# A change to a kernel

A Trainium2 kernel in raw Bass. Each change is traced through the code before it is run; then its result is given, and at the end why.

## The inputs

From the reference program:

~~~python
D_MODEL = 1024
BATCH = 1
SEQ = 256
DEPTH = 2
DEC_BATCH = 8
DEC_SEQ = 16
PAST_LEN = 128
CHUNK = 64
N_META = 16
MIX_WIDTH = D_MODEL
ATTN_WIDTH = MIX_WIDTH // 2
POOL_WIDTH = MIX_WIDTH - ATTN_WIDTH
HEAD_DIM = 64
N_HEADS = ATTN_WIDTH // (2 * HEAD_DIM)
POOL_WINDOWS = (2, 4, 8, 16)
N_POOL_GROUPS = len(POOL_WINDOWS)
POOL_GROUP_WIDTH = POOL_WIDTH // N_POOL_GROUPS
POOL_STATE = max(POOL_WINDOWS) - 1
IN_COLS = 3 * ATTN_WIDTH + POOL_WIDTH
N_EXPERTS = 16
N_EXPERT_GROUPS = 4
EXPERTS_PER_GROUP = N_EXPERTS // N_EXPERT_GROUPS
TOP_K = 2
D_EXPERT = D_MODEL // 2
Q_BLOCK = 128
ALPHA = (2 * DEPTH) ** 0.25
BETA = (8 * DEPTH) ** -0.25
LN_EPS = 1e-5
kernel_name = 'hybrid_stream_diffattn_pool_grouped_moe'
_drawn_inputs = setup_inputs
def setup_inputs(seed: int = 0) -> dict:
    key = jax.random.key(seed)
    ks = jax.random.split(key, 24)
    f32 = jnp.float32
    def nrm(k, shape, scale):
        return jax.random.normal(k, shape, f32) * scale
    v_col_scale = jnp.ones((IN_COLS,), f32).at[2 * ATTN_WIDTH:3 * ATTN_WIDTH].set(BETA)
    return {
        'x_prompt': nrm(ks[0], (BATCH, SEQ, D_MODEL), 1.0),
        'x_sample': nrm(ks[1], (DEC_BATCH, DEC_SEQ, D_MODEL), 1.0),
        'cache_k': nrm(ks[2], (DEPTH, DEC_BATCH, PAST_LEN, N_HEADS, 2 * HEAD_DIM), 1.0),
        'cache_v': nrm(ks[3], (DEPTH, DEC_BATCH, PAST_LEN, N_HEADS, 2 * HEAD_DIM), BETA),
        'state_pool': nrm(ks[4], (DEPTH, DEC_BATCH, POOL_STATE, POOL_WIDTH), 1.0),
        'meta_tokens': nrm(ks[5], (N_META, D_MODEL), 1.0),
        'ln_in_g': 1.0 + nrm(ks[6], (D_MODEL,), 0.05),
        'ln_in_b': nrm(ks[7], (D_MODEL,), 0.02),
        'w_in': nrm(ks[8], (DEPTH, D_MODEL, IN_COLS), D_MODEL ** -0.5) * v_col_scale,
        'lambda_qk': nrm(ks[9], (DEPTH, 4, HEAD_DIM), 0.1),
        'subln_w': 1.0 + nrm(ks[10], (DEPTH, 2 * HEAD_DIM), 0.05),
        'w_pool': nrm(ks[11], (DEPTH, N_POOL_GROUPS, POOL_GROUP_WIDTH, POOL_GROUP_WIDTH), POOL_GROUP_WIDTH ** -0.5),
        'pool_scale': 1.0 + nrm(ks[12], (DEPTH, POOL_WIDTH), 0.1),
        'w_out': nrm(ks[13], (DEPTH, MIX_WIDTH, D_MODEL), MIX_WIDTH ** -0.5 * BETA),
        'ln1_g': 1.0 + nrm(ks[14], (DEPTH, D_MODEL), 0.05),
        'ln1_b': nrm(ks[15], (DEPTH, D_MODEL), 0.02),
        'router_w': nrm(ks[16], (D_MODEL, N_EXPERTS), D_MODEL ** -0.5),
        'router_b': nrm(ks[17], (N_EXPERTS,), 0.01),
        'w_gate': nrm(ks[18], (DEPTH, N_EXPERTS, D_MODEL, D_EXPERT), D_MODEL ** -0.5),
        'w_up': nrm(ks[19], (DEPTH, N_EXPERTS, D_MODEL, D_EXPERT), D_MODEL ** -0.5),
        'w_down': nrm(ks[20], (DEPTH, N_EXPERTS, D_EXPERT, D_MODEL), D_EXPERT ** -0.5 * BETA),
        'ln2_g': 1.0 + nrm(ks[21], (DEPTH, D_MODEL), 0.05),
        'ln2_b': nrm(ks[22], (DEPTH, D_MODEL), 0.02),
    }
def setup_inputs(seed=0):
    import zlib
    import numpy as np
    out = dict(_drawn_inputs(seed))
    spreads = {}
    factors = {}
    for name, (base, spread) in spreads.items():
        noise = np.random.default_rng([zlib.crc32(name.encode()), seed]).standard_normal(out[name].shape)
        drawn = base * np.exp(spread * noise) if base else spread * noise
        out[name] = __import__('jax').numpy.asarray(drawn.astype(out[name].dtype))
    for name, factor in factors.items():
        out[name] = (out[name] * factor).astype(out[name].dtype)
    return out
~~~

## The kernel

This version passes the check below. Parts that the changes do not touch are left out, as marked.

~~~python
from contextlib import ExitStack
import numpy as np
import concourse.bass as bass
from concourse import mybir
F32 = mybir.dt.float32
F32R = mybir.dt.float32r
I32 = mybir.dt.int32
U32 = mybir.dt.uint32
ALU = mybir.AluOpType
ACT = mybir.ActivationFunctionType
X = mybir.AxisListType.X
DEPTH, D, NMETA, SEQ, DB, DS, PAST = 2, 1024, 16, 256, 8, 16, 128
P = 128
KT = D // P
# ... lines 15 to 20 stand in the diff
NE, NG, EPG = 16, 4, 4
DE = 512
ALPHA = float((2 * DEPTH) ** 0.25)
EPS = 1e-5
STATE = 15
WINDOWS = (2, 4, 8, 16)
SLOTS = 6
CH = 4096
GROUP = (3, 2, 1, 0)
# ... lines 30 to 36 left out
NORMS = 4
C_ID, C_LN, C_HALF, C_EARLY = 0, 128, 128 + 16 * NORMS, 130 + 16 * NORMS
C_TRI = C_EARLY
# ... lines 40 to 42 left out
C_SUB, C_SCALE, C_RW, C_RB, C_END = (C_POOL + n for n in (64, 66, 74, 202, 218))
def columns(v):
    return v.reshape(-1, P).T
def table(inputs):
# ... lines 47 to 53 left out
    scale = np.asarray(inputs["pool_scale"]).reshape(DEPTH, NG, P)[:, list(GROUP)]
# ... lines 55 to 86 left out
def tiles_of(l):
    return range(4) if l + 1 < DEPTH else range(3)
# ... lines 89 to 101 left out
CHUNK_ORDER = [m for j in range(-1, 11) for m in CHUNKS_AT[j]]
# ... lines 103 to 126 left out
def program(nc, t, o):
    ctx = ExitStack()
    with ctx:
        start = {}
        def sb(name, shape, dt=F32):
            out = ctx.enter_context(nc.sbuf_tensor(name, shape, dt))
            start[name] = nc.sbuf_base - 4 * int(np.prod(shape[1:]))
            return out
        def rounded(name, base, first, n):
            return nc.alloc_sbuf_tensor_at(name, [P, n], F32R, offset=start[base] + 4 * first)
        def sem(name):
            return ctx.enter_context(nc.semaphore(name))
# ... lines 139 to 145 stand in the diff
        N = sb("N", [P, 4885])
        DD = sb("DD", [P, 4 * NTOK])
        qz = sb("qz", [P, HEADS, DB // 2, 2, 2 * DS])
        wpool = sb("wpool", [P, 4, P])
        cols = sb("cols", [P, DEPTH])
        lam = sb("lam", [P, 8])
        stats = sb("stats", [P, 4, 16])
        gates = sb("gates", [P, 4, 2])
        idx = sb("idx", [P, 2, NE], U32)
        more_rounds = sb("more_rounds", [1, 1], I32)
        ident, tri, ones = (CT[:, c:c + P] for c in (C_ID, C_TRI, C_ONE))
# ... lines 157 to 165 left out
        V = M[:, 4416:6464].rearrange("p (t n) -> p t n", t=4)
# ... lines 167 to 196 left out
        seat0 = N[:, 788:1300].rearrange("p (t s) -> p t s", t=4)
        where8 = sb("where8", [P, 8], U32)
        rwg, rwb = sb("rwg", [P, KT, NE]), sb("rwb", [P, KT, NE])
        rw_sum, rw_all = sb("rw_sum", [P, 2, NE]), sb("rw_all", [P, 2, NE])
        offset, lgt, mean_rstd = sb("offset", [P, NE]), sb("lgt", [P, NE]), sb("mean_rstd", [P, 4])
        rw = CT[:, C_RW:C_RW + KT * NE].rearrange("p (k e) -> p k e", k=KT)
        rb_ = CT[:, C_RB:C_RB + NE]
        xg = [M[:, 1024 * i:1024 * i + 1024] for i in range(2)]
        x_hi = [rounded(f"x_hi{i}", "M", 2048 + 1024 * i, 1024) for i in range(2)]
        x_lo = [rounded("x_lo0", "N", 3840, 1024), rounded("x_lo1", "DD", 0, 1024)]
        w_hi = [rounded(f"w_hi{i}", buf, at, SUB) for i, (buf, at) in
# ... lines 208 to 215 stand in the diff
        XOhi = rounded("XOhi", "FT", 0, KT * NTOK)[:, :].rearrange("p (k n) -> p k n", k=KT)
        OTlo = rounded("OTlo", "M", 2048, HEADS * NTOK)[:, :].rearrange("p (k n) -> p k n", k=HEADS)
        D4lo = rounded("D4lo", "DD", 0, 4 * NTOK)[:, :].rearrange("p (k n) -> p k n", k=4)
        h_hi, h_lo = rounded("h_hi", "M", 6656, 512), rounded("h_lo", "DD", 1024, 512)
        h_hi_end, h_lo_end = rounded("h_hi_end", "M", 2048, 512), rounded("h_lo_end", "M", 2560, 512)
        ob = [M[:, 4096 + 1024 * i:5120 + 1024 * i] for i in range(2)]
        hid = M[:, 6144:6656]
        gb = M[:, 4160:6208].rearrange("p (k n) -> p k n", k=2)
        gb_two = M[:, 0:2048].rearrange("p (k n) -> p k n", k=2)
        END = DEPTH - 1
        seat_gate = N[:, 400:416]
        at_two = N[:, 416:432].rearrange("p (t k e) -> p t k e", t=4, k=2)
        at_end = N[:, 432:440].rearrange("p (t e) -> p t e", t=4)
        spread = rounded("spread", "N", 440, 2 * NTOK)[:, :].rearrange("p (e n) -> p e n", e=2)
        seat_end = [N[:, 1300 + 512 * e:1812 + 512 * e].rearrange("p (t s) -> p t s", t=4) for e in range(2)]
# ... lines 231 to 234 left out
        TURN_BANKS = [(4, 7), (2, 3), (5, 6), (1, 1)]
# ... lines 236 to 246 left out
        early_in, consts_in, lq_in, gb_in = sem("early_in"), sem("consts_in"), sem("lq_in"), sem("gb_in")
# ... lines 248 to 251 left out
        ln_var, ln_rstd, z_done, h_done = sem("ln_var"), sem("ln_rstd"), sem("z_done"), sem("h_done")
# ... lines 253 to 256 left out
        ft_lo = [sem(f"ft_lo{l}") for l in range(DEPTH)]
        proj_ps, proj_sb, qz_done = sem("proj_ps"), sem("proj_sb"), sem("qz_done")
# ... lines 259 to 280 left out
        h_scaled, mean_done = sem("h_scaled"), sem("mean_done")
        zeros_set, ys_zero = sem("zeros_set"), sem("ys_zero")
        share_ps, share_in = sem("share_ps"), sem("share_in")
        end_hi, h_turned, first_kept = sem("end_hi"), sem("h_turned"), sem("first_kept")
        half_end, end_lo = sem("half_end"), sem("end_lo")
        y_in = [sem(f"y_in{i}") for i in range(4)]
        comb = sem("combined")
        y_out = sem("y_out")
        rank_moved = sem("rank_moved")
        last_mean = sem("last_mean")
        seat0_done, shared = sem("seat0_done"), sem("shared")
        xt_half_ps, xt_half_hi, xt_half_lo = sem("xt_half_ps"), sem("xt_half_hi"), sem("xt_half_lo")
# ... lines 293 to 298 stand in the diff
        OUT_SLOT = (0, 2)
        DENSE = [2, 1, 2, 1, 0, 0]
        def dense_use(s, l, rb):
            return DENSE[s] * l + PAIRS * rb
        def round_use(s, l, rb, r):
            return DENSE[s] * (l + 1) + PAIRS * (rb + r)
        def w_chunk(m):
            h, c = m // 4, m % 4
            lo = w_lo[:, h * CH:(h + 1) * CH]
            return (a.rearrange("p (k n) -> p k n", k=KT)[:, :, c * P:(c + 1) * P] for a in (ring[:, h, :], lo))
        def first_column(l, m):
            return NMETA if m % 4 == Q_ and l + 1 == DEPTH else 0
        def wp(n):
            return wp_hi[n % 4][:, :].rearrange("p (k e) -> p k e", k=KT)
# ... lines 313 to 328 left out
        def xo(what):
            k, c = XO[what]
            hi = XOq[:, k, c] if what == "heads01" else XOhi[:, k, c]
# ... lines 332 to 335 left out
        def xo_rows(k, j):
            c = slice(TC[j], TC[j] + TN[j])
            lo = OTlo[:, k, c] if k < HEADS else D4lo[:, k - HEADS, c]
# ... lines 339 to 343 left out
        def order(q):
            return (0, 1, 3, 2) if q == 0 else tuple(tiles_of((q - 1) // 2))
        def ln_count(q, n):
            return sum(len(order(p)) for p in range(q)) + n + 1
# ... lines 348 to 352 left out
        LN2 = [2, 4]
        TURNED = [0, 4, 8, 8]
        DVE_TURNS = 4
        def sum_count(l, n):
            return sum(len(order(LN2[m])) for m in range(l)) + n + 1
# ... lines 358 to 363 left out
        def turn_rows(n, half, rows):
            at = turn_at(n, 4 * half)
# ... lines 366 to 372 left out
        def _(sp):
            def load(s, view):
                n = view.shape[-1]
                sp.dma_start(ring[:, s, :].rearrange("p (k n) -> p k n", n=n), view).then_inc(landed[s], 16)
# ... lines 377 to 427 left out
            sp.dma_start(H[:, 0, :], t["x_prompt"][0, 0:P, :]).then_inc(x_in[0], 16)
            sp.dma_start(H[:, 1, :], t["x_prompt"][0, P:2 * P, :]).then_inc(x_in[1], 16)
            sp.dma_start(H[0:NMETA, 3, :], t["meta_tokens"]).then_inc(x_in[3], 16)
            sp.dma_start(H[:, 2, :], t["x_sample"].rearrange("b t n -> (b t) n")).then_inc(x_in[2], 16)
            for l in range(DEPTH):
# ... lines 433 to 435 left out
                for s in (1, 3, 2) if l > 0 else range(4):
                    load_in(l, s, more if l > 0 else 0, rb)
                    if l == 0 and s == 0:
                        for k, row in ((0, t["ln_in_g"]), (1, t["ln_in_b"])):
                            sp.dma_start(gb[:, k, :], row.partition_broadcast(P)).then_inc(gb_in, 16)
# ... lines 441 to 443 left out
                        sp.dma_start(CT[:, C_EARLY:C_END], t["table"][:, C_EARLY:C_END]).then_inc(consts_in, 16)
                for half, s in enumerate(OUT_SLOT):
                    sp.wait_ge(proj_ps, 16 * l + 1 + max(POS[4 * s + c] for c in range(4)))
                    load(s, t["w_out"][l, :, 512 * half:512 * half + 512].rearrange("(k p) n -> p k n", p=P))
                    if l == 0:
                        if half == 0:
                            sp.wait_ge(zeros_set, 1)
                        sp.dma_start(ys[half][0:768, :].rearrange("(a p) n -> p a n", p=64),
                                     zeros.unsqueeze(1).broadcast_to([64, 12, D])).then_inc(ys_zero, 16)
                        sp.dma_start(ys[half][768:2 * NTOK, :], zeros[0:32]).then_inc(ys_zero, 16)
# ... lines 454 to 466 left out
                for k, row in ((0, t["ln2_g"][l]), (1, t["ln2_b"][l])):
                    sp.dma_start(gb_two[:, k, :], row.partition_broadcast(P)).then_inc(gb_in, 16)
            for j in tiles_of(DEPTH - 1):
                dst = o["y_prompt"][0, P * j:P * (j + 1), :] if j < 2 else o["y_sample"].rearrange("b t n -> (b t) n")
                sp.wait_ge(h_done, ln_count(LN2[-1], j))
                sp.dma_start(dst, H[:, j, :]).then_inc(y_out, 16)
            sp.wait_ge(y_out, 48)
        @block.tensor
        def _(pe):
            def chunk(s, use):
                pe.wait_ge(landed[s], 16 * (use + 1))
            def turn_z(n):
# ... lines 479 to 483 left out
                for ks in (range(DVE_TURNS), range(DVE_TURNS, KT)):
                    for k in ks:
                        bank, at = turned_at(0, n, k)
# ... lines 487 to 489 left out
            def turn_sum(l, n):
# ... lines 491 to 494 left out
                pe.wait_ge(hx_act, TURNED[q] + n)
                for ks in (range(DVE_TURNS), range(DVE_TURNS, KT)):
                    for k in ks:
                        bank, at = turned_at(q, n, k)
                        mm = pe.transpose(PS[:, bank, at:at + TN[j]], H[0:TN[j], j, k * P:(k + 1) * P],
                                          ident[0:TN[j], 0:TN[j]])
# ... lines 501 to 513 stand in the diff
                pe.wait_ge(hx_dve, TURNED[q] + n + 1)
                pe.wait_ge(hx_act, TURNED[q] + n + 1)
                if n >= 1:
                    pe.wait_ge(ex_done, 4 * l + n)
                for k in range(KT):
                    mm = pe.matmul(PS[0:TN[j], 4, 0:NE], FT[:, k, TC[j]:TC[j] + TN[j]], rwg[:, k, :], start=(k == 0),
                                   stop=(k == KT - 1))
# ... lines 521 to 561 left out
            def term(n, a, b, c, start=False, stop=False):
                for k in range(KT):
                    mm = pe.matmul(PS[:, n % 2, c], a[:, k, :], b[:, k, c], start=(start and k == 0),
                                   stop=(stop and k == KT - 1))
                return mm
            def first_two(l):
                if l > 0:
# ... lines 569 to 574 stand in the diff
                early, late, whole = slice(0, TC[2]), slice(TC[2], NTOK), slice(0, NTOK)
                hi = [wp(n) for n in range(2)]
                lo = [list(w_chunk(CHUNK_ORDER[n]))[1] for n in range(2)]
                pe.wait_ge(ft_hi, 4 * l + 3)
                pe.wait_ge(wp_hi_done, 16 * l + 1)
                term(0, hi[0], FThi, early, start=True)
                pe.wait_ge(wp_lo_done, 16 * l + 1)
                term(0, lo[0], FThi, early)
                pe.wait_ge(ft_lo[l], 3)
                term(0, hi[0], FTlo, early, stop=True)
                pe.wait_ge(wp_hi_done, 16 * l + 2)
                pe.wait_ge(ft_hi, 4 * l + 4)
                term(1, hi[1], FThi, whole, start=True)
                pe.wait_ge(wp_lo_done, 16 * l + 2)
                term(1, lo[1], FThi, whole)
                term(0, hi[0], FThi, late, start=True)
                term(0, lo[0], FThi, late)
                pe.wait_ge(ft_lo[l], 4)
                term(0, hi[0], FTlo, late, stop=True).then_inc(proj_ps, 1)
                term(1, hi[1], FTlo, whole, stop=True).then_inc(proj_ps, 1)
            def proj(l, m):
# ... lines 596 to 607 stand in the diff
                pe.wait_ge(state_in, 16 * (l + 1))
                for g in range(4):
                    mm = pe.transpose(PS[:, bank, g * 120:(g + 1) * 120], spin[0:120, g * P:(g + 1) * P],
                                      ident[0:120, 0:120])
                mm.then_inc(task_ps, 1)
            def rows_turned(l, kind, h):
                bank = task_bank(l, TASK[l][kind, h])
                c, src = {"v": (V_, vT), "u": (U_, D4[:, h, :])}[kind]
                pe.wait_ge(proj_sb, 16 * l + POS[chunk_of(c, h)] + 1)
                for y, x in enumerate((1, 2) if kind == "u" else range(4)):
                    mm = pe.transpose(PS[0:TN[x], bank, y * P:(y + 1) * P], src[:, TC[x]:TC[x] + TN[x]], ident)
                mm.then_inc(task_ps, 1)
            def pooled(l, g):
# ... lines 621 to 628 left out
                pe.matmul(PS[:, bank, 0:NTOK], wpool[:, g, :], D4[:, g, :], start=True, stop=True).then_inc(task_ps, 1)
            def scores(l, i):
# ... lines 631 to 633 left out
                if kind == "frames0":
                    pe.wait_ge(proj_sb, 16 * l + POS[chunk_of(K_, h)] + 1)
# ... lines 636 to 718 left out
            def out_part(l, n, ks, halves=(0, 1), first=False, last=False):
                j = order(LN1[l])[n]
                for k in ks:
                    hi, lo = xo_rows(k, j)
# ... lines 723 to 730 left out
            def out_early(l, j):
                if j == 11:
                    pe.wait_ge(proj_sb, 16 * (l + 1))
# ... lines 734 to 801 left out
            def first_x(l, n):
                tiles = order(LN1[l])
                j = tiles[n]
                pe.wait_ge(h_done, ln_count(LN1[l], n))
# ... lines 806 to 845 left out
            def moe_round(l, rb, r, seated):
# ... lines 847 to 856 left out
                def up_half(i, par, n, js, by_halves=False):
                    E = 16 * (rb + r) + 2 * i + par
                    for j in js:
                        lo = quarter(3 * par + n, j)[1]
# ... lines 861 to 895 left out
                def down(i, par, first, js=range(4), hidden=(h_hi, h_lo), bank=5):
# ... lines 897 to 905 left out
                    for j in js:
                        lo = quarter(5 if par == 0 else 2, j)[1]
# ... lines 908 to 920 left out
                def down_end(E, bank):
                    for half in range(2):
                        e = slice(half * 512, (half + 1) * 512)
                        for j in (2, 3):
                            lo = quarter(2, j)[1]
# ... lines 926 to 1015 left out
            for l in range(DEPTH):
# ... lines 1017 to 1023 left out
                with pe.If(more > 0):
                    pe.wait_ge(sum_kept[l], len(tiles_of(l)))
# ... lines 1026 to 1036 left out
        def _(dve):
# ... lines 1038 to 1046 left out
            def ln_front(q, j):
# ... lines 1048 to 1053 left out
                dve.tensor_scalar(st[:, 14:15], st[:, 13:14], EPS, None, ALU.add).then_inc(ln_var, 1)
            def ln_z(n):
# ... lines 1056 to 1058 left out
                dve.wait_ge(ln_rstd, n + 1)
# ... lines 1060 to 1063 left out
            def ln_h_gain(q, n, out):
                j = order(q)[n]
                if n == 0:
                    dve.wait_ge(gb_in, 32 * (q + 1))
                return did(dve.scalar_tensor_tensor(out, H[0:TN[j], j, :], stats[0:TN[j], j, 12:13],
                                                    gb[0:TN[j], 0, :], ALU.subtract, ALU.mult))
            def ln_h_shift(q, n, src, gained_at):
                j = order(q)[n]
                after(gained_at)
                dve.scalar_tensor_tensor(H[0:TN[j], j, :], src, stats[0:TN[j], j, 15:16], gb[0:TN[j], 1, :], ALU.mult,
                                         ALU.add).then_inc(h_done, 1)
            def turned_h(n):
# ... lines 1076 to 1079 left out
                for k in range(DVE_TURNS):
                    c = C_LN + k
                    bank, at = turned_at(0, n, k)
# ... lines 1083 to 1110 left out
            def ft_rest(q, n):
# ... lines 1112 to 1114 left out
                dve.tensor_tensor(FTlo[:, :, c], FT[:, :, c], FThi[:, :, c].bitcast(F32), ALU.subtract
                                  ).then_inc(ft_lo[0], 1)
            def w_split(l, n):
                w, lo = w_chunk(CHUNK_ORDER[n])
                dve.wait_ge(wp_hi_done, 16 * l + n + 1)
                dve.tensor_tensor(lo, w, wp(n).bitcast(F32), ALU.subtract).then_inc(wp_lo_done, 1)
            def wo_split(l, half, quarter):
                w, hi, lo = wo(half, quarter)
                dve.wait_ge(wo_hi_done, wo_count(l, half, quarter))
                dve.tensor_tensor(lo, w, hi.bitcast(F32), ALU.subtract).then_inc(wo_lo_done, 1)
            def front(l, i):
# ... lines 1126 to 1131 left out
                if kind == "meta":
# ... lines 1133 to 1137 left out
                    dve.tensor_tensor(xm, xm, mx.unsqueeze(2).broadcast_to([NMETA, 8, NMETA]),
                                      ALU.subtract).then_inc(score_max, 1)
# ... lines 1140 to 1207 left out
            def qz_filled(l, h):
                dve.wait_ge(proj_sb, 16 * l + POS[chunk_of(Q_, h)] + 1)
# ... lines 1210 to 1213 left out
            def choose(l, n, offset_at, placed_at):
# ... lines 1215 to 1245 left out
                dve.tensor_tensor(mask[p, j, :], oh[p, j, 0, :], oh[p, j, 1, :], ALU.add).then_inc(mask_done, 1)
# ... lines 1247 to 1274 left out
            def index(rb, r, bank):
                dve.wait_ge(idx_ps, rb + r + 1)
                dve.tensor_scalar(idx[:, :, :], PS[:, bank, 0:2 * NE].rearrange("p (k e) -> p k e", k=2), FAR, None,
                                  ALU.add).then_inc(idx_ready, 1)
                return dve.tensor_copy(seat_gate, PS[:, bank, 2 * NE:3 * NE])
            def last_share(l, partial):
                dve.wait_ge(share_ps, l + 1)
                after(partial)
                dve.tensor_tensor(seat_gate, seat_gate, PS[:, 5, 0:NE], ALU.add).then_inc(share_in, 1)
# ... lines 1284 to 1304 left out
            def moe_round(l, rb, r, seated):
# ... lines 1306 to 1319 left out
                def split_up(i, par, n, js):
                    E = 16 * (rb + r) + 2 * i + par
                    for j in js:
                        w, lo = quarter(3 * par + n, j)
                        dve.wait_ge(up_hi, 8 * E + 4 * n + j + 1)
                        dve.tensor_tensor(lo, w, w_hi[j][:, :].bitcast(F32), ALU.subtract).then_inc(up_lo, 1)
                def split_down(i, par, js):
                    E = 16 * (rb + r) + 2 * i + par
                    for j in js:
                        w, lo = quarter(5 if par == 0 else 2, j)
# ... lines 1330 to 1348 left out
                def first_rest():
                    dve.wait_ge(end_hi, 3 * l + 1)
                    dve.scalar_tensor_tensor(ob_lo[0][:, :].rearrange("p (b n) -> p b n", b=2), PS[:, 5:7, :],
                                             seat_gate[:, NE - 2:NE - 1],
                                             ob_hi[0][:, :].bitcast(F32).rearrange("p (b n) -> p b n", b=2),
                                             ALU.mult, ALU.subtract).then_inc(o_sb, 1)
                def last_rest(half):
                    c = slice(512 * half, 512 * half + 512)
                    dve.wait_ge(end_hi, 3 * l + 2 + half)
                    dve.scalar_tensor_tensor(ob_lo[1][:, c], PS[:, half, :], seat_gate[:, NE - 1:NE],
                                             ob_hi[1][:, c].bitcast(F32), ALU.mult, ALU.subtract).then_inc(end_lo, 1)
# ... lines 1360 to 1447 left out
            def sum_added(l, n, accum_out):
                j = order(LN2[l])[n]
                bank = SUM_BANKS[n]
                dve.wait_ge(sum_ps, sum_count(l, n))
                dve.wait_ge(y_in[j], 32 * (l + 1))
                h = H[0:TN[j], j, :].rearrange("p (b n) -> p b n", b=2)
                return dve.scalar_tensor_tensor(h, PS[0:TN[j], bank:bank + 2, :], 1.0, h, ALU.mult,
                                                ALU.add, accum_out=accum_out)
            def mean_taken(l, n):
                j = order(LN2[l])[n]
                st = stats[0:TN[j], j, :]
                c = did(sum_added(l, n, st[:, 12:13]))
# ... lines 1460 to 1465 stand in the diff
                if n == 0:
                    dve.wait_ge(gb_in, 32 * (LN2[l] + 1))
                dve.wait_ge(mean_done, sum_count(l, n))
                return did(dve.scalar_tensor_tensor(gained_rows[n % 2][p], H[p, j, :], stats[p, j, 13:14],
                                                    gb_two[p, 0, :], ALU.add, ALU.mult))
            def shifted(l, n, c):
                j = order(LN2[l])[n]
                p = slice(0, TN[j])
                after(c)
                dve.wait_ge(ln_rstd, ln_count(LN2[l], n))
                dve.scalar_tensor_tensor(H[p, j, :], gained_rows[n % 2][p], stats[p, j, 15:16], gb_two[p, 1, :],
                                         ALU.mult, ALU.add).then_inc(h_done, 1)
            def turned_rest(l, n):
# ... lines 1479 to 1485 left out
                last.then_inc(ft_lo[l + 1], 1)
            def other_rounds(l, rb, R):
# ... lines 1488 to 1492 left out
                dve.wait_ge(sum_kept[l], len(tiles_of(l)))
# ... lines 1494 to 1496 left out
                dve.wait_ge(rest_in[l], 32 * len(tiles_of(l)))
                dve.memset(PS[:, :, :], 0.0).then_inc(sum_kept[l], 1)
                dve.wait_ge(sum_kept[l], len(tiles_of(l)) + 1)
            def closing(l):
                if l + 1 == DEPTH:
                    for n in range(len(tiles_of(l))):
                        mean_taken(l, n)
                    gain_at = gained(l, 0)
                    for n in range(len(tiles_of(l))):
                        shifted(l, n, gain_at)
                        if n + 1 < len(tiles_of(l)):
# ... lines 1508 to 1530 stand in the diff
            for n, j in enumerate(order(0)):
                dve.wait_ge(x_in[j], 16)
                ln_front(0, j)
                if n >= 1:
                    ln_z(n - 1)
                if n >= 2:
# ... lines 1537 to 1539 left out
            w_split(0, 0)
# ... lines 1541 to 1566 left out
            for l in range(DEPTH):
# ... lines 1568 to 1591 left out
                for n, j in enumerate(tiles):
# ... lines 1593 to 1616 left out
                    dve.wait_ge(ln_rstd, ln_count(q, n))
# ... lines 1618 to 1633 left out
                rb = rb + R
        @block.scalar
        def _(act):
            def load_gb(q, g, b):
                for k, row in ((0, g), (1, b)):
                    act.dma_start(gb[:, k, :], row.partition_broadcast(P)).then_inc(gb_in, 16)
            def load_ck(l, h):
# ... lines 1641 to 1651 stand in the diff
                act.wait_ge(hx_ps, 2 * (TURNED[q] + n) + 2)
                bank, _ = turned_at(q, n, DVE_TURNS)
                act.activation(FT[:, DVE_TURNS:KT, TC[j]:TC[j] + TN[j]],
                               PS[:, bank, :].rearrange("p (k n) -> p k n", k=KT - DVE_TURNS)[:, :, 0:TN[j]], ACT.Copy
                               ).then_inc(hx_act, 1)
            def turned_h(n):
                j = order(0)[n]
                act.wait_ge(hx_ps, 2 * n + 2)
                for k in range(DVE_TURNS, KT):
                    c = C_LN + k
                    bank, at = turned_at(0, n, k)
# ... lines 1663 to 1665 left out
            def ft_split(q, n):
# ... lines 1667 to 1670 left out
                act.activation(FThi[:, :, c], FT[:, :, c], ACT.Copy).then_inc(ft_hi, 1)
            def w_split(l, rb, n):
                m = CHUNK_ORDER[n]
                h = m // 4
                if all(POS[4 * h + c] >= n for c in range(4)):
                    act.wait_ge(landed[h], 16 * (dense_use(h, l, rb) + 1))
                if n >= 4:
                    act.wait_ge(proj_ps, 16 * l + n - 3)
                act.activation(wp(n), list(w_chunk(m))[0], ACT.Copy).then_inc(wp_hi_done, 1)
            def squared_rows(l, n):
                j = order(LN2[l])[n]
                p = slice(0, TN[j])
                act.wait_ge(mean_done, sum_count(l, n))
                if n >= 1:
                    act.wait_ge(ln_var, ln_count(LN2[l], n - 1))
                act.activation(square_rows[p], H[p, j, :], ACT.Square, bias=stats[p, j, 13:14], accum_out=stats[p, j, 14:15]).then_inc(ln_var, 1)
            def squared_last(l, j):
                p = slice(0, TN[j])
# ... lines 1689 to 1694 stand in the diff
                act.wait_ge(h_turned, 4 * l + n + 1)
                for half, bank in enumerate(TURN_BANKS[n]):
                    k = slice(4 * half, 4 * half + 4)
                    last = act.activation(FThi[:, k, c], turn_rows(n, half, TN[j]),
                                          ACT.Copy)
                last.then_inc(ft_hi, 1)
            def proj(l, m):
                h, c, n = m // 4, m % 4, POS[m]
                act.wait_ge(proj_ps, 16 * l + n + 1)
                if c == V_ and h > 0:
# ... lines 1705 to 1711 stand in the diff
                return 4 + i % 2, emptied(l, i)[1]
            def state_kept(l):
                bank, _ = task(l, "state", 0)
                act.activation(stT, PS[:, bank, 0:480].rearrange("p (g n) -> p g n", g=4),
                               ACT.Copy).then_inc(task_act, 1)
            def k_rows(l, heads):
                for h in heads:
# ... lines 1719 to 1721 left out
                    act.activation(kout[:, 0:3, c], PS[:, bank, 0:384].rearrange("p (t e) -> p t e", t=3), ACT.Copy)
                    act.activation(kmeta[:, c], PS[0:NMETA, bank, 384:512], ACT.Copy).then_inc(k_kept, 1)
# ... lines 1724 to 1731 left out
            def v_rows(l, h):
                bank, done = task(l, "v", h)
                dst = V[:, :, h * P:(h + 1) * P]
                act.activation(dst[:, 0:3, :], PS[:, bank, 0:384].rearrange("p (t e) -> p t e", t=3), ACT.Copy)
                act.activation(dst[0:NMETA, 3, :], PS[0:NMETA, bank, 384:512], ACT.Copy).then_inc(task_act, 1)
# ... lines 1737 to 1744 left out
            def u_rows(l, g):
# ... lines 1746 to 1748 left out
                else:
                    act.wait_ge(h_done, ln_count(LN2[l - 1], 3) if l else ln_count(0, 3))
                act.activation(uout, PS[:, bank, 0:256].rearrange("p (t e) -> p t e", t=2),
                               ACT.Copy).then_inc(task_act, 1)
# ... lines 1753 to 1757 left out
            def pooled(l, g):
                bank, _ = task(l, "pm", g)
                if g == 1:
                    act.activation(rw_all[:, :, :].rearrange("p k e -> p (k e)"), PS[:, bank, NTOK:NTOK + 2 * NE],
                                   ACT.Copy).then_inc(rw_in, 1)
                act.activation(D4[:, g, :], PS[:, bank, 0:NTOK], ACT.Copy,
                               scale=CT[:, C_SCALE + 4 * l + g:C_SCALE + 4 * l + g + 1]).then_inc(task_act, 1)
            def exps(l, i):
# ... lines 1766 to 1768 left out
                if kind == "meta":
                    xm = x[0:NMETA].rearrange("p m n -> p (m n)")[:, 0:128]
                    act.activation(xm, xm, ACT.Exp, scale=SCALE).then_inc(exp_done, 1)
# ... lines 1772 to 1778 left out
            def squared(l, i):
                if UNITS[l][i][0] == "meta":
                    bank, _ = task(l, "meta_av", i)
                    for g in range(HEADS):
                        last = act.activation(N[0:NMETA, P * g:P * g + P], PS[0:NMETA, bank, g * P:(g + 1) * P], ACT.Square,
                                              scale=P ** -0.5, accum_out=ssq[0:NMETA, 12 + g:13 + g])
# ... lines 1785 to 1801 left out
            def wo_split(l, rb, half, quarter):
                s = OUT_SLOT[half]
                w, hi, _ = wo(half, quarter)
# ... lines 1805 to 1810 left out
                act.activation(hi, w, ACT.Copy).then_inc(wo_hi_done, 1)
            def xo_split(l, what, task):
                x, hi, _ = xo(what)
                act.wait_ge(task_act, emptied(l, TASK[l][task])[1])
                act.activation(hi, x, ACT.Copy).then_inc(xo_hi, 1)
            def moe_round(l, rb, r, seated):
# ... lines 1817 to 1830 left out
                def split_up(i, par, n, js):
                    E = E0 + 2 * i + par
                    for j in js:
# ... lines 1834 to 1841 left out
                        act.activation(w_hi[j][:, :], quarter(3 * par + n, j)[0], ACT.Copy).then_inc(up_hi, 1)
                def split_down(i, par, js, last=False):
                    E = E0 + 2 * i + par
                    for j in js:
# ... lines 1846 to 1852 left out
                        act.activation(w_hi[j][:, :], quarter(5 if par == 0 else 2, j)[0], ACT.Copy).then_inc(down_hi, 1)
# ... lines 1854 to 1857 left out
                def hid_turned(i, par, hi=h_hi):
                    E = E0 + 2 * i + par
                    act.wait_ge(ht_ps, E + 1)
                    act.activation(hi[:, :], PS[:, 4, :], ACT.Copy).then_inc(ht_hi, 1)
                def result(i, par, bank=5):
# ... lines 1863 to 1868 left out
                    act.activation(ob[par].rearrange("p (b n) -> p b n", b=2), PS[:, bank:bank + 2, :], ACT.Copy,
                                   scale=seat_gate[:, bass.ds(2 * i + par, 1)]).then_inc(o_sb, 1)
                def first_rounded():
                    act.wait_ge(down_used, 4 * (E0 + NE - 2) + 4)
                    act.activation(ob_hi[0][:, :].rearrange("p (b n) -> p b n", b=2), PS[:, 5:7, :], ACT.Copy,
                                   scale=seat_gate[:, NE - 2:NE - 1]).then_inc(end_hi, 1)
# ... lines 1875 to 1925 left out
                if seated:
                    n = NTOK if l == 0 else P * len(tiles_of(l))
                    act.wait_ge(spread_ps, l + 1)
                    act.activation(spread[:, :, 0:n], PS[:, 2:4, 0:n], ACT.Copy).then_inc(spread_sb, 1)
# ... lines 1930 to 1939 left out
                    act.wait_ge(o_sb, E0 + NE - 1)
                    result(PAIRS - 1, 1, 0)
            def closing(l, rb):
                if l + 1 == DEPTH:
                    for n in range(len(tiles_of(l))):
                        squared_rows(l, n)
# ... lines 1946 to 1959 stand in the diff
            act.wait_ge(early_in, 16)
            rb = 0
            act.activation(lam[:, 7:8], CT[:, C_ID:C_ID + 1], ACT.Exp)
            turned_h(0)
            turned_h(1)
            w_split(0, rb, 0)
            ft_split(0, 0)
            ft_split(0, 1)
            turned_h(2)
            ft_split(0, 2)
            w_split(0, rb, 1)
            turned_h(3)
            ft_split(0, 3)
            w_split(0, rb, 2)
# ... lines 1974 to 1980 stand in the diff
                        w_split(l, rb, POS[m] + 3)
                    proj(l, m)
                    if l == 0 and POS[m] == 0:
# ... lines 1984 to 1989 stand in the diff
                    if j % 3 == 0 and 1 < h <= HEADS:
                        load_cv(l, h - 1)
                    if j < 11:
                        for m in CHUNKS_AT[j]:
                            if POS[m] + 3 < 16:
                                w_split(l, rb, POS[m] + 3)
# ... lines 1996 to 2064 left out
        def _(pool):
# ... lines 2066 to 2071 left out
            def ln_power(q, n):
                p = slice(0, TN[order(q)[n]])
                j = order(q)[n]
                pool.wait_ge(ln_var, ln_count(q, n))
                if q in LN1 and n + 1 == len(order(q)):
                    then(pool.tensor_scalar(stats[p, j, 14:15], stats[p, j, 14:15], 1.0 / D, EPS, ALU.mult, ALU.add))
                pool.tensor_tensor(stats[p, j, 15:16], stats[p, j, 14:15], half[p, 0:1], ALU.pow
                                   ).then_inc(ln_rstd, 1)
# ... lines 2080 to 2084 left out
            def row_power(l, n):
                j = order(LN2[l])[n]
                st = stats[0:TN[j], j, :]
                pool.wait_ge(ln_var, ln_count(LN2[l], n))
                then(pool.tensor_scalar(st[:, 14:15], st[:, 14:15], 1.0 / D, EPS, ALU.mult, ALU.add))
                pool.tensor_tensor(st[:, 15:16], st[:, 14:15], half[0:TN[j], 0:1], ALU.pow).then_inc(ln_rstd, 1)
            def results_added(l):
                pool.wait_ge(h_scaled, l + 1)
                for k in range(2):
                    for j in order(LN2[l]):
                        if k == 1:
                            pool.wait_ge(y_in[j], 32 * l + 16)
                        pool.dma_start(H[0:TN[j], j, :], result_rows(l, k, j), accum_op=ALU.add).then_inc(y_in[j], 16)
            def rest_added(l):
                for k in range(2):
                    for j in tiles_of(l):
                        pool.dma_start(H[0:TN[j], j, :], result_rows(l, k, j), accum_op=ALU.add).then_inc(rest_in[l], 16)
                    pool.wait_ge(rest_in[l], 16 * (k + 1) * len(tiles_of(l)))
            def pooling_sums(l, g):
                pool.wait_ge(proj_sb, 16 * l + POS[chunk_of(U_, g)] + 1)
# ... lines 2105 to 2114 left out
                src, s, lo = ue, 1, 0
                for n in range(GROUP[g] + 1):
                    dst = (wa, wb)[n % 2]
# ... lines 2118 to 2120 left out
            def pooling_means(l, g):
# ... lines 2122 to 2129 left out
                pool.tensor_tensor(D4[:, g, DEC:NTOK].rearrange("p (b n) -> p b n", b=DB),
                                   win[:, EXT:EW].rearrange("p (b n) -> p b n", b=DB)[:, :, STATE:STATE + DS],
                                   dec[:, :, STATE:STATE + DS], ALU.subtract).then_inc(d4_done, 1)
            def xo_rest(l, what):
                x, hi, lo = xo(what)
                pool.wait_ge(xo_hi, xo_count(l, what))
                pool.tensor_tensor(lo, x, hi.bitcast(F32), ALU.subtract).then_inc(xo_lo, 1)
# ... lines 2137 to 2163 left out
            def rows_out(l, n):
                j = order(LN1[l])[n]
                pool.wait_ge(h_done, ln_count(LN1[l], n))
                pool.dma_start(xs[P * j:P * j + TN[j], :], H[0:TN[j], j, :]).then_inc(xs_out, 16)
# ... lines 2168 to 2208 left out
            for l in range(DEPTH):
# ... lines 2210 to 2251 left out
                pool.wait_ge(xs_out, 64 * l + 16 * len(tiles_of(l)))
# ... lines 2253 to 2261 left out
                with pool.Else():
                    for j in tiles_of(l):
                        pool.wait_ge(y_in[j], 32 * (l + 1))
                    pool.dma_start(ys[l][0:768, :].rearrange("(a p) n -> p a n", p=64),
                                   zeros.unsqueeze(1).broadcast_to([64, 12, D])).then_inc(ys_again[l], 16)
                    pool.dma_start(ys[l][768:2 * NTOK, :], zeros[0:32]).then_inc(ys_again[l], 16)
# ... lines 2268 to 2316 left out
~~~

## The check

Each version is built for the chip and then run in the instruction-level simulator with its race detector on. The run must end, and the outputs must be finite and agree with the reference within bounds. A version can fail by a data race, a semaphore race, a deadlock, NaN or inf, wrong values, a read of memory that it has not written, or a refusal by the build. The simulator fills memory that was never written with NaN and refuses most reads of bytes that still belong to an earlier tile.

## Change 1, to the kernel above

~~~diff
--- before.py
+++ after.py
@@ -15,6 +15,7 @@
 HEADS, HD = 4, 64
 AW = HEADS * 2 * HD
 NTOK = NMETA + SEQ + DB * DS
+WIDE = NTOK + 2
 TC = [16, 144, 272, 0]
 TN = [128, 128, 128, 16]
 DEC = TC[2]
@@ -139,7 +140,7 @@
         PS = ctx.enter_context(nc.psum_tensor("PS", [P, 8, 512], F32))
         ring = sb("ring", [P, SLOTS, CH])
         H = sb("H", [P, 4, D])
-        FT = sb("FT", [P, KT, NTOK])
+        FT = sb("FT", [P, KT, WIDE])
         QK = sb("QK", [P, 2 * HEADS * NTOK])
         CT = sb("CT", [P, C_END - 0])
         M = sb("M", [P, 7216])
@@ -208,8 +209,9 @@
                 enumerate((("QK", 0), ("N", 2816), ("QK", SUB), ("QK", 2 * SUB)))]
         w_lo = rounded("w_lo", "ring", 0, SLOTS * CH)
         wp_hi = [rounded(f"wp_hi{i}", "ring", 4 * CH + SUB * i, SUB) for i in range(4)]
-        FThi = rounded("FThi", "ring", 5 * CH, KT * NTOK)[:, :].rearrange("p (k n) -> p k n", k=KT)
-        FTlo = rounded("FTlo", "FT", 0, KT * NTOK)[:, :].rearrange("p (k n) -> p k n", k=KT)
+        FThi = rounded("FThi", "ring", 5 * CH, KT * WIDE)[:, :].rearrange("p (k n) -> p k n", k=KT)
+        FTlo = rounded("FTlo", "FT", 0, KT * WIDE)[:, :].rearrange("p (k n) -> p k n", k=KT)
+        diag = [N[:, 1024 + 128 * i:1152 + 128 * i] for i in range(4)]
         wo_hi = [rounded(f"wo_hi{i}", "ring", s * CH, CH)[:, :].rearrange("p (k n) -> p k n", k=KT)
                  for i, s in enumerate((1, 4))]
         XOq = rounded("XOq", "QK", 0, 2 * NTOK)[:, :].rearrange("p (k n) -> p k n", k=2)
@@ -293,6 +295,9 @@
         pool_past_wait = sem("pool_past_wait")
         seat_end_done, spread_ps, spread_sb, sum_ps = (
             sem("seat_end_done"), sem("spread_ps"), sem("spread_sb"), sem("sum_ps"))
+        h_gained, diag_done, bias_hi, shift_in = (
+            sem("h_gained"), sem("diag_done"), sem("bias_hi"), sem("shift_in"))
+        shift_cols = sb("shift_cols", [P, 16])
         sum_kept, rest_in, ys_again = ([sem(f"{what}{l}") for l in range(DEPTH)]
                                        for what in ("sum_kept", "rest_in", "ys_again"))
         block = ctx.enter_context(nc.Block())
@@ -501,13 +506,14 @@
                     mm.then_inc(hx_ps, 1)
             def turn_h(l, n):
                 j = order(LN2[l])[n]
-                pe.wait_ge(h_done, ln_count(LN2[l], n))
+                pe.wait_ge(h_gained, n + 1)
+                pe.wait_ge(diag_done, n + 1)
                 if n == 2:
                     pe.wait_ge(comb, 3 * (l + 1))
                 for k in range(KT):
                     at = turn_at(n, k)
-                    mm = pe.transpose(PS[:, TURN_BANKS[n][k // 4], at:at + TN[j]],
-                                      H[0:TN[j], j, k * P:(k + 1) * P], ident[0:TN[j], 0:TN[j]])
+                    mm = pe.matmul(PS[:, TURN_BANKS[n][k // 4], at:at + TN[j]], H[0:TN[j], j, k * P:(k + 1) * P],
+                                   diag[n][0:TN[j], 0:TN[j]], start=True, stop=True)
                 mm.then_inc(h_turned, 1)
             def logits(l, n):
                 j, q = order(LN1[l])[n], LN1[l]
@@ -569,6 +575,7 @@
                     turn_h(l - 1, 2)
                     turn_h(l - 1, 3)
                     pe.wait_ge(ft_hi, 4 * l + 4)
+                    pe.wait_ge(bias_hi, 1)
                     proj(l, CHUNK_ORDER[0])
                     proj(l, CHUNK_ORDER[1])
                     return
@@ -596,12 +603,12 @@
                 n = POS[m]
                 if n >= 2:
                     pe.wait_ge(proj_sb, 16 * l + n - 1)
-                hi, lo, c = wp(n), list(w_chunk(m))[1], slice(first_column(l, m), NTOK)
+                hi, lo, c = wp(n), list(w_chunk(m))[1], slice(first_column(l, m), WIDE if l > 0 else NTOK)
                 pe.wait_ge(wp_hi_done, 16 * l + n + 1)
                 term(n, hi, FThi, c, start=True)
                 pe.wait_ge(wp_lo_done, 16 * l + n + 1)
                 term(n, lo, FThi, c)
-                pe.wait_ge(ft_lo[l], 4)
+                pe.wait_ge(ft_lo[l], 5 if l > 0 else 4)
                 term(n, hi, FTlo, c, stop=True).then_inc(proj_ps, 1)
             def state_turned(l):
                 bank = task_bank(l, TASK[l]["state", 0])
@@ -1460,6 +1467,26 @@
                 after(c)
                 dve.sem_inc(first_kept if n == 0 else comb, 1)
                 dve.tensor_scalar(st[:, 13:14], st[:, 12:13], -1.0 / D, None, ALU.mult).then_inc(mean_done, 1)
+            def gained_here(l, n):
+                j = order(LN2[l])[n]
+                p = slice(0, TN[j])
+                if n == 0:
+                    dve.wait_ge(gb_in, 32 * (LN2[l] + 1))
+                dve.wait_ge(mean_done, sum_count(l, n))
+                dve.wait_ge(ln_var, ln_count(LN2[l], n))
+                dve.scalar_tensor_tensor(H[p, j, :], H[p, j, :], stats[p, j, 13:14], gb_two[p, 0, :], ALU.add,
+                                         ALU.mult).then_inc(h_gained, 1)
+            def bias_rest(l):
+                b = C_LN + 16 * LN2[l] + KT
+                dve.wait_ge(bias_hi, 1)
+                dve.tensor_tensor(FTlo[:, :, NTOK:WIDE], CT[:, b:b + KT].unsqueeze(2).broadcast_to([P, KT, 2]),
+                                  FThi[:, :, NTOK:WIDE].bitcast(F32), ALU.subtract).then_inc(ft_lo[l + 1], 1)
+            def rows_finished(l):
+                dve.wait_ge(h_turned, 4)
+                dve.wait_ge(ln_rstd, ln_count(LN2[l], 3))
+                for n, j in enumerate(tiles_of(l + 1)):
+                    dve.scalar_tensor_tensor(H[:, j, :], H[:, j, :], stats[:, j, 15:16], gb_two[:, 1, :], ALU.mult,
+                                             ALU.add).then_inc(h_done, 2 if n == 2 else 1)
             def gained(l, n):
                 j = order(LN2[l])[n]
                 p = slice(0, TN[j])
@@ -1508,23 +1535,21 @@
                             gain_at = gained(l, n + 1)
                     return
                 mean_taken(l, 0)
-                gain0 = gained(l, 0)
-                shifted(l, 0, gain0)
                 mean_taken(l, 1)
-                gain1 = gained(l, 1)
+                gained_here(l, 0)
                 mean_taken(l, 2)
-                shifted(l, 1, gain1)
-                gain2 = gained(l, 2)
+                gained_here(l, 1)
                 mean_taken(l, 3)
-                shifted(l, 2, gain2)
-                gain3 = gained(l, 3)
-                shifted(l, 3, gain3)
+                gained_here(l, 2)
+                gained_here(l, 3)
                 w_split(l + 1, 0)
                 for n in range(4):
                     turned_rest(l, n)
+                bias_rest(l)
                 w_split(l + 1, 1)
                 w_split(l + 1, 2)
                 w_split(l + 1, 3)
+                rows_finished(l)
             w_read = {}
             then(dve.memset(lam[:, 6:7], EPS))
             then(dve.memset(qz[:, :, :, :, :].rearrange("p h c o t -> p (h c o t)"), 0.0))
@@ -1641,11 +1666,13 @@
                 if h > 0:
                     act.wait_ge(score_ps, BASE[l] + 3 * h)
                 elif l > 0:
-                    act.wait_ge(h_done, ln_count(LN2[l - 1], 3))
+                    act.wait_ge(h_gained, 4)
                 act.dma_start(M[:, 0:1024], t["cache_k"][l, h]).then_inc(ck_in, 16)
             def load_cv(l, h):
                 if h > 0:
                     act.wait_ge(cv_used, HEADS * l + h)
+                elif l > 0:
+                    act.wait_ge(h_done, ln_count(LN2[l - 1], 3))
                 act.dma_start(M[:, 1024:2048], t["cache_v"][l, h]).then_inc(cv_in, 16)
             def turned_sum(q, n):
                 j = order(q)[n]
@@ -1689,6 +1716,16 @@
                 act.wait_ge(last_mean, l + 1)
                 act.activation(square_rows[p], H[p, j, :], ACT.Square, scale=-1.0, bias=stats[p, j, 12:13],
                                accum_out=stats[p, j, 14:15]).then_inc(ln_var, 1)
+            def diagonal(l, n):
+                j = order(LN2[l])[n]
+                p = slice(0, TN[j])
+                act.wait_ge(ln_rstd, ln_count(LN2[l], n))
+                act.activation(diag[n][p, 0:TN[j]], ident[p, 0:TN[j]], ACT.Copy, scale=stats[p, j, 15:16]
+                               ).then_inc(diag_done, 1)
+            def bias_rounded(l):
+                b = C_LN + 16 * LN2[l] + KT
+                act.activation(FThi[:, :, NTOK:WIDE], CT[:, b:b + KT].unsqueeze(2).broadcast_to([P, KT, 2]), ACT.Copy
+                               ).then_inc(bias_hi, 1)
             def turned_hi(l, n):
                 j = order(LN2[l])[n]
                 c = slice(TC[j], TC[j] + TN[j])
@@ -1705,7 +1742,13 @@
                     act.wait_ge(task_ps, TASK_BASE[l] + TASK[l]["v", h - 1] + 1)
                 dst = {Q_: qT[:, h, :], K_: kT[:, h, :], V_: vT, U_: D4[:, h, :]}[c]
                 at = slice(first_column(l, m), NTOK)
-                act.activation(dst[:, at], PS[:, n % 2, at], ACT.Copy).then_inc(proj_sb, 1)
+                if l > 0:
+                    act.activation(shift_cols[:, n:n + 1], PS[:, n % 2, NTOK:NTOK + 1], ACT.Copy).then_inc(shift_in, 1)
+                    act.wait_ge(shift_in, n + 1)
+                    act.activation(dst[:, at], PS[:, n % 2, at], ACT.Identity,
+                                   bias=shift_cols[:, n:n + 1]).then_inc(proj_sb, 1)
+                else:
+                    act.activation(dst[:, at], PS[:, n % 2, at], ACT.Copy).then_inc(proj_sb, 1)
             def task(l, kind, n):
                 i = TASK[l][kind, n]
                 act.wait_ge(task_ps, TASK_BASE[l] + i + 1)
@@ -1946,14 +1989,19 @@
                     return
                 squared_rows(l, 0)
                 squared_rows(l, 1)
+                diagonal(l, 0)
+                squared_rows(l, 2)
+                diagonal(l, 1)
                 turned_hi(l, 0)
-                squared_rows(l, 2)
+                bias_rounded(l)
+                squared_rows(l, 3)
+                diagonal(l, 2)
                 w_split(l + 1, rb, 0)
+                diagonal(l, 3)
                 turned_hi(l, 1)
-                squared_rows(l, 3)
-                w_split(l + 1, rb, 1)
                 turned_hi(l, 2)
                 turned_hi(l, 3)
+                w_split(l + 1, rb, 1)
                 w_split(l + 1, rb, 2)
                 w_split(l + 1, rb, 3)
             act.dma_start(CT[:, 0:C_EARLY], t["table"][:, 0:C_EARLY]).then_inc(early_in, 16)
@@ -1974,7 +2022,8 @@
             for l in range(DEPTH):
                 act.dma_start(spin[0:120, :], t["state_pool"][l].rearrange("b s n -> (b s) n")).then_inc(state_in, 16)
                 load_ck(l, 0)
-                load_cv(l, 0)
+                if l == 0:
+                    load_cv(l, 0)
                 act.dma_start(wpool[:, :, :], t["w_pool"][l].rearrange("g c e -> c g e")).then_inc(wpool_in, 16)
                 for m in CHUNKS_AT[-1]:
                     if l == 0 or POS[m] > 0:
@@ -1984,6 +2033,8 @@
                         act.wait_ge(lam_sum, DEPTH)
                         act.activation(lam[:, 2:6], lam[:, 2:6], ACT.Exp).then_inc(lam_exp, 1)
                 state_kept(l)
+                if l > 0:
+                    load_cv(l, 0)
                 units = len(UNITS[l])
                 for j in range(15):
                     h = j // 3
~~~

### Trace

1. Hunks in order.
- `WIDE = NTOK + 2`: 16+256+128 = 400, so 402.
- `FT` gains two columns per k; `FThi` and `FTlo` take the new stride; `diag[i]` is placed on `N[:, 1024 + 128 * i:1152 + 128 * i]`.
- Four semaphores and `shift_cols` [128,16].
- `turn_h` becomes a matmul of H by `diag`, waiting on `h_gained` and `diag_done`; `first_two` waits `bias_hi`; `proj` streams up to column 402 when l > 0 and waits `ft_lo` at 5.
- DVE: `gained_here`, `bias_rest`, `rows_finished`, and a new `closing`.
- ACT: `load_ck` and `load_cv` waits, `diagonal`, `bias_rounded`, biased `proj`, a new `closing`, and a moved `load_cv(l, 0)`.

2. Sizes. FT grows by 8*2*4 = 64 bytes and `shift_cols` adds 64. `FThi` needs 8*402 = 3216 words in ring slot 5 of 4096, so it fits. `FTlo` covers exactly FT. A PSUM bank holds 512 fp32 columns, so 402 columns stay in bank n % 2.

3. Are columns 400:402 written before `proj` reads them for l = 1? `bias_rounded` writes `FThi[:, :, NTOK:WIDE]` and increments `bias_hi`; PE waits `bias_hi, 1`. `bias_rest` writes the FTlo pair and makes the fifth `ft_lo[1]` increment after four `turned_rest`. `proj` waits 5. Layer 0 still streams `slice(0, NTOK)`. Both reads are covered.

4. The arithmetic. The row is ((x - mean) g) rstd + b. The matmul with diag(rstd) gives the turned first term, and W^T b reaches column 400 of the projection. ACT copies that column to `shift_cols[:, n:n + 1]`, waits `shift_in, n + 1`, then applies Identity with that bias. Only l = 1 uses `shift_in`, so 16 counts suffice. `b = C_LN + 16*2 + 8` fits a table of 16 columns per norm, though the table's filling lines are left out.

5. Transposing matmuls. Each k uses its own 128 or fewer columns with start and stop both set. The Trainium skill's PSUM page says `first_mm` clears bits over the bank, not data; nothing accumulates onto these groups afterwards, so four groups in one bank are harmless. Operands are both fp32 from SBUF.

6. Waits of DVE and ACT in `closing(0)`. DVE: mean 0, mean 1, gain 0 (needs `ln_var` of tile 0), mean 2, gain 1, mean 3, gain 2, gain 3. ACT: square 0, square 1, diagonal 0, square 2, diagonal 1, turn 0, bias, square 3, diagonal 2, weight split 0, diagonal 3. Gain 2 needs square 2, for which ACT needs nothing of DVE later than mean 2. Square 3 sits behind `turned_hi(0)`, which needs gain 0 and diagonal 0, both earlier. `turn_h(2)` needs `comb` 3, met by mean 3. No cycle appears in the printed lines.

7. H overwritten in place. `gained_here` waits `ln_var` for its tile, so ACT's square has read H. `rows_finished` waits `h_turned, 4`, so PE has read H, and h_turned itself follows `h_gained`. The `h_done` increments are 1, 1, 2, giving the old total of four.

8. M aliases. `gb_two[:, 0]` is M 0:1024 and `gb_two[:, 1]` is M 1024:2048. `load_ck` waits `h_gained, 4`, after the last gain read. `load_cv` waits the final `h_done`, after the last shift read. The split is right. The moved `load_cv` stands after `state_kept`; DVE's `rows_finished` needs of ACT only what it issued up to the end of `closing`.

9. What else lives on N 1024:1536? `seat0` is 788:1300. `spread = rounded("spread", "N", 440, 2 * NTOK)` is 440:1240, viewed as [e, 400], so e = 1 occupies 840:1240. `seat_end[0]` is 1300:1812. Hence `diag[0]` (1024:1152) and `diag[1]` (1152:1280) cover tail columns of `spread` for e = 1.

10. Is `spread` live in `closing(0)`? ACT writes it in `moe_round` with `n = NTOK if l == 0`, so layer 0 fills all 400 columns. Its shape, slots on partitions by tokens, makes it the stationary operand of the sums that DVE awaits at `sum_ps`; those PE lines are left out. With token columns by TC, tile 1 reads 840+144 = 984:1112 and tile 2 reads 1112:1240. With columns by P*j, tile 1 reads 968:1096, tile 2 1096:1224, tile 3 1224:1240. Under either layout `diag[0]` overlaps tile 2's columns, by 40 or 56 words.

11. Does something order `diagonal(0, 0)` after tile 2's sum? ACT issues it after `squared_rows(0, 1)`. That waits `mean_done` at `sum_count(0, 1)`, which follows DVE's `dve.wait_ge(sum_ps, sum_count(l, n))` with n = 1, hence a count of two. `diagonal` itself waits only `ln_rstd` of tile 0. The wait that stands for tile 2, in `squared_rows(0, 2)`, comes after `diagonal(l, 0)` on ACT. PE issues tile 2's sum with its own count of three. So tile 1's reads are closed, and tile 2's are not: PE may still read `spread` there while ACT writes diag[0].

12. Could PE order close it from the other side? `turn_h(0, 0)` waits `diag_done`, but that orders later PE work after the write, not the sum before it. `first_kept` and `comb` signal DVE's reads of PSUM and make PE wait, never ACT. The only hope is that the left-out code finishes all of tile 2's matmuls before the second `sum_ps` increment; the tile-by-tile counts argue against that. Under the P*j layout `diag[1]` adds a like conflict with tile 3, since `diagonal(l, 1)` precedes `squared_rows(l, 3)`.

13. `diag[2]` and `diag[3]` overlap `seat_end[0]` at 1300:1536. `spread` was copied after `spread_ps`, so seat_end's transposes are past.

14. Weighing: counts, aliases in M, and the mathematics hold. The fault most likely met first is ACT's write of `diag[0]` on N against PE's read of tile 2's `spread`, with no semaphore between them. The hidden sum loop is the remaining uncertainty. The forecast is a data race in SBUF.

Verdict before the run: it fails with a data race (chance of passing: 27 in 100).

### Result

The version read memory that it had not written, or went out of bounds.

~~~text
RuntimeError: Attempt to read data for sbuf tensor XOhi_67 (id: 48) accessed memory that's potentially conflicting with
  - FT (line 133, 
~~~

## Trying a fix

The cut message names a read of `XOhi` and the overlapping tensor `FT`; its line 133 is the allocation inside `sb`, not the reader. Change 1 gave `FT` rows of 402 words, while `XOhi`, placed on `FT` from word 0, kept rows of 400. `FT[:, k, c]` therefore covers `XOhi[:, k, c + 2k]`. Before the change a turned sum of tile 0 overwrote only tile 0's columns 16:144 of `XOhi`. Now it reaches columns 16+2k to 144+2k, so for k = 7 it takes 144:158, which belong to tile 1. Likely, as the loop is left out, later tiles' output products still read `XOhi` while earlier tiles are being turned into `FT`. The two unwritten columns of each `FT` row also fall inside `XOhi` rows. A repair can restore equal strides; changing the `XOhi` view does so, with no extra wait, and keeps the wide `FT`. `FThi` and `FTlo` already match.

~~~diff
--- before.py
+++ after.py
@@ -216,5 +216,5 @@
                  for i, s in enumerate((1, 4))]
         XOq = rounded("XOq", "QK", 0, 2 * NTOK)[:, :].rearrange("p (k n) -> p k n", k=2)
-        XOhi = rounded("XOhi", "FT", 0, KT * NTOK)[:, :].rearrange("p (k n) -> p k n", k=KT)
+        XOhi = rounded("XOhi", "FT", 0, KT * WIDE)[:, :].rearrange("p (k n) -> p k n", k=KT)
         OTlo = rounded("OTlo", "M", 2048, HEADS * NTOK)[:, :].rearrange("p (k n) -> p k n", k=HEADS)
         D4lo = rounded("D4lo", "DD", 0, 4 * NTOK)[:, :].rearrange("p (k n) -> p k n", k=4)
~~~

With rows of 402 words in both views, a write of one tile's `FT` columns again touches only that tile's `XOhi` columns, and the 3216 words fit `FT` exactly. A left-out view that merges whole rows of `XOhi` could break, which seems unlikely. The larger risk is a hidden second fault: `diag[0]` and `diag[1]` lie on the tail of `spread`, which the sums of later tiles may still be reading, as steps 9 to 12 argue. The outcome is about even. Chance of passing: 50 in 100.

The patched version failed with a data race.

~~~text
RaceCondition: Single-core race (core 0)
WRITE(N) without proper synchronization with prior op READ(spread_74) which is PE instruction #2371, but this WRITE is only synchronized with PE instructions through #2363.
Prior Instruction I-2824 :  PE Matmult out=[dt.float32@PS_set+512:[[4096, 128], [1, 512]]] in=[dt.float32r@x_lo1_52_set+512:[[1024, 128], [1, 512]], dt.float32r@spread_74_set+656:[[800, 128], [1, 128]]] start_tensor_calc=False stop_tensor_calc=True tile_size=(128, 128) tile_position=(0, 0)  update:S[sum_ps]++1
Current Instruction I-10896 : ACT Activation wait:S[ln_rstd]>=9 out=[dt.float32@N_set+1024:[[4885, 128], [1, 128]]] in=[dt.float32@CT_set:[[1616, 128], [1, 128]], 0, dt.float32@stats_set+15:[[64, 128], [1, 1]], 0] func=ActivationFunctionType.Copy  update:S[diag_done]++1
~~~

### A second try, on top of the first

The first fault is gone; another one that it hid now shows, and it is the one that step 11 of the trace named. `spread` begins at word 440 of `N`, so PE instruction #2371, reading `spread` from +656, reads words 1096:1224. The ACT write at +1024 is `diag[0]`, words 1024:1152. Its wait `ln_rstd` >= 9 reaches PE only through #2363, while the `sum_ps` increment of #2371 comes later. The +656 is 400 + 2 * 128, hence the P*j layout: tile 3 reads 1224:1240, under `diag[1]`, whose write also precedes ACT's wait for tile 3. Change 1's `diag` line and the two early diagonals set this off. ACT has to wait until all four sums have been issued and completed. A wait on `sum_ps` in `diagonal` covers both diagonals; moving `diag` would need words whose other uses are left out.

~~~diff
--- before.py
+++ after.py
@@ -1721,4 +1721,5 @@
                 p = slice(0, TN[j])
                 act.wait_ge(ln_rstd, ln_count(LN2[l], n))
+                act.wait_ge(sum_ps, sum_count(l, 3))
                 act.activation(diag[n][p, 0:TN[j]], ident[p, 0:TN[j]], ACT.Copy, scale=stats[p, j, 15:16]
                                ).then_inc(diag_done, 1)
~~~

The fourth `sum_ps` increment follows every sum read of `spread`, so both overlaps close. DVE reaches the means without needing a diagonal, hence the wait can deadlock only if left-out PE code places `turn_h` before the last sum, which is unlikely. Later layer 1 aliases on `M` and `N`, and the values of the folded bias, have not yet been tested by a complete run, so a third fault remains possible. Passing is somewhat more likely than not. Chance of passing: 60 in 100.

The patched version passed the check.

The patch cures both faults the runs showed, though the two hunks passed only together, and not on a chip. `diagonal(l, 0)` needs three sums and now waits for four, so the second try was wrong that it has to wait for all four; by the layout in the message `sum_count(l, min(n + 2, 3))` would do (not run). The second try also credits `ln_rstd` >= 9 with too much: that count needs only tile 0's square, and so only the first sum. ACT has the second sum from the `mean_done` wait in `squared_rows(0, 1)`, as step 11 says. The first try guessed the left-out PE interleaving, and wrongly put unwritten columns "of each `FT` row" inside `XOhi`: for k = 7 they are words 3214:3216, past its end at 3200.

## Why change 1 failed

Views that take turns over the same bytes have to agree in row pitch where they are retired column by column; otherwise each write through one view has to wait for the reads of all the words it really covers in the other. This comes from the code's aliasing; equal pitches of 400 protected these lines before. A chip does not know names: if the left-out loop interleaves as the first try supposes, it would multiply the overwritten words and give wrong sums (not run).

The second rule is that a wait orders a write only after the reads its count covers. Before the change ACT wrote no `diag` on `N`, so this overlap did not exist.

The trace in hindsight. Step 2's figures hold, but it fell short: it found that "`FTlo` covers exactly FT" and stopped, without listing the other views of FT. `XOhi` was never visited. Growing the buffer was taken as only a question of space, though `rounded("XOhi", "FT", 0, KT * NTOK)` is printed.

Steps 9 to 12 named the race of `diag[0]` with `spread`, and the second run confirmed it under the P*j layout. Step 14 was false in calling it the fault most likely met first, and the verdict named the wrong kind for the first run, since the pitch fault hid the race.

Step 5 was wrong in its count of "four groups in one bank": `TURN_BANKS[3]` is (1, 1), so tile 3 puts all eight in bank 1. Its conclusion stands, since each group is one matmul with start and stop both set, and nothing accumulates onto it afterwards.

Step 9 also quoted `seat0` at 788:1300, which meets `diag[0]` to `diag[2]`, and never closed it. The patched version keeps that overlap and passed.

To carry over. When a shared buffer's row pitch changes, list every view placed on that buffer and compare pitches: where tiles are retired column by column, one view left at the old pitch can overlap another tile's live columns, unless a wait covers those reads.
